# A change to a kernel

A Trainium2 kernel in Tile. Each change is traced through the code before it is run; then its result is given, and at the end why.

## The inputs

From the reference program:

~~~python
D_MODEL = 2048
BATCH = 1
SEQ = 256
DEPTH = 1
DEC_BATCH = 8
DEC_SEQ = 8
PAST_LEN = 2048
PAGE_SIZE = 128
MIX_WIDTH = D_MODEL
S5_WIDTH = MIX_WIDTH // 2
S5_GROUP = 16
S5_GROUPS = S5_WIDTH // S5_GROUP
S5_STATE = 64
HGRN_WIDTH = MIX_WIDTH - S5_WIDTH
HGRN_DK = 128
HGRN_DV = 128
HGRN_HEADS = HGRN_WIDTH // HGRN_DK
HGRN_CHUNK = 64
D_FF = 128 * ((8 * D_MODEL // 3 + 127) // 128)
IN_WIDTH = S5_WIDTH + 4 * HGRN_WIDTH
EPS = 1e-6
S5_DT_MIN = 1e-3
S5_DT_MAX = 1e-1
kernel_name = 'hymba_s5_hgrn2_macaron_decode_step'
_drawn_inputs = setup_inputs
def setup_inputs(seed: int = 0) -> dict:
    key = jax.random.key(seed)
    ks = jax.random.split(key, 32)
    f32 = jnp.float32
    nrm = lambda k, shape, s: jax.random.normal(k, shape, f32) * s
    G, N, Cg = S5_GROUPS, S5_STATE, S5_GROUP
    lam_im = (jnp.pi * jnp.arange(N, dtype=f32))[None, None, :] + nrm(ks[20], (DEPTH, G, N), 0.01)
    return {
        'x_prompt': nrm(ks[0], (BATCH, SEQ, D_MODEL), 1.0),
        'x_sample': nrm(ks[1], (DEC_BATCH, DEC_SEQ, D_MODEL), 1.0),
        'state_s5_re': nrm(ks[2], (DEPTH, DEC_BATCH, G, N), 0.3),
        'state_s5_im': nrm(ks[3], (DEPTH, DEC_BATCH, G, N), 0.3),
        'state_hgrn': nrm(ks[4], (DEPTH, DEC_BATCH, HGRN_HEADS, HGRN_DK, HGRN_DV), 0.5),
        'norm_pre': 1.0 + nrm(ks[5], (DEPTH, 3, D_MODEL), 0.02),
        'norm_post': 1.0 + nrm(ks[6], (DEPTH, 3, D_MODEL), 0.02),
        'ffn1_w_gate': nrm(ks[7], (DEPTH, D_MODEL, D_FF), D_MODEL ** -0.5),
        'ffn1_w_up': nrm(ks[8], (DEPTH, D_MODEL, D_FF), D_MODEL ** -0.5),
        'ffn1_w_down': nrm(ks[9], (DEPTH, D_FF, D_MODEL), D_FF ** -0.5),
        'ffn2_w_gate': nrm(ks[10], (DEPTH, D_MODEL, D_FF), D_MODEL ** -0.5),
        'ffn2_w_up': nrm(ks[11], (DEPTH, D_MODEL, D_FF), D_MODEL ** -0.5),
        'ffn2_w_down': nrm(ks[12], (DEPTH, D_FF, D_MODEL), D_FF ** -0.5),
        'w_in': nrm(ks[13], (DEPTH, D_MODEL, IN_WIDTH), D_MODEL ** -0.5),
        'w_out': nrm(ks[14], (DEPTH, MIX_WIDTH, D_MODEL), MIX_WIDTH ** -0.5),
        's5_lam_re': -0.5 + nrm(ks[15], (DEPTH, G, N), 0.01),
        's5_lam_im': lam_im,
        's5_log_dt': jax.random.uniform(ks[16], (DEPTH, G), f32,
                                        math.log(S5_DT_MIN), math.log(S5_DT_MAX)),
        's5_b_re': nrm(ks[17], (DEPTH, G, N, Cg), (2 * Cg) ** -0.5),
        's5_b_im': nrm(ks[18], (DEPTH, G, N, Cg), (2 * Cg) ** -0.5),
        's5_c_re': nrm(ks[19], (DEPTH, G, Cg, N), N ** -0.5),
        's5_c_im': nrm(ks[21], (DEPTH, G, Cg, N), N ** -0.5),
        's5_d': nrm(ks[22], (DEPTH, S5_WIDTH), 1.0),
        's5_w_glu': nrm(ks[23], (DEPTH, S5_WIDTH, S5_WIDTH), S5_WIDTH ** -0.5),
        's5_b_glu': nrm(ks[24], (DEPTH, S5_WIDTH), 0.01),
        'hgrn_lb': nrm(ks[25], (DEPTH, HGRN_WIDTH), 0.1),
        'hgrn_norm': 1.0 + nrm(ks[26], (DEPTH, HGRN_WIDTH), 0.02),
    }
def setup_inputs(seed=0):
    import zlib
    import numpy as np
    out = dict(_drawn_inputs(seed))
    spreads = {}
    factors = {'norm_post': 2.949, 's5_lam_re': 4.365, 's5_b_glu': 8.0, 'hgrn_norm': 4.708}
    for name, (base, spread) in spreads.items():
        noise = np.random.default_rng([zlib.crc32(name.encode()), seed]).standard_normal(out[name].shape)
        drawn = base * np.exp(spread * noise) if base else spread * noise
        out[name] = __import__('jax').numpy.asarray(drawn.astype(out[name].dtype))
    for name, factor in factors.items():
        out[name] = (out[name] * factor).astype(out[name].dtype)
    return out
~~~

## The kernel

This version passes the check below. Parts that the changes do not touch are left out, as marked.

~~~python
from itertools import groupby
import numpy as np
import concourse.bass as bass
from concourse import mybir
F32 = mybir.dt.float32
F32R = mybir.dt.float32r
I32 = mybir.dt.int32
AF = mybir.ActivationFunctionType
OP = mybir.AluOpType
D = 2048
KC = D // 128
T = 320
TP = 256
TS = T - TP
# ... lines 15 to 18 left out
EPS = 1e-6
HALF = 1024
LEAD = 3
RAW = 2
PAIR = 2
HOLD = 8
# ... lines 25 to 34 stand in the diff
TAKE = 2
# ... lines 36 to 42 stand in the diff
    units = []
    def wide(blocks):
        tiles = [(w, k, c, key, k == 0, k == KC - 1, ("xg", k)) for k in range(KC) for (w, c, key) in blocks]
        for i in range(0, len(tiles), 16):
            units.append(tiles[i:i + 16])
    def full(w, c, key):
        units.append([(w, k, c, key, k == 0, k == KC - 1, ("xg", k)) for k in range(KC)])
    def ffn(n):
        g, u, dn = f"ffn{n}_w_gate", f"ffn{n}_w_up", f"ffn{n}_w_down"
        starts = np.cumsum([0] + GROUPS).tolist()
        def down(gi):
            f0, nf = starts[gi], GROUPS[gi]
            per = 2 if nf > 4 else 4
            for j in range(0, KC, per):
                units.append([(dn, f0 + f, j + b, ("d", n, gi, j + b), f == 0, f == nf - 1, ("hid", n, f0 + f))
# ... lines 58 to 65 left out
    def mixer():
# ... lines 67 to 70 left out
        for hd in range(NH):
            for part in (2, 1, 3, 4):
                full(*z(8 * part + hd))
        def half(w, r0, n, key, rhs):
            for j in range(0, n, 2):
# ... lines 76 to 78 left out
                units.append([(w, r0 + k, j + b, (key, j + b), k == 0, k == 7, (rhs, k)) for b, k in order])
        half("s5_w_glu", 0, 8, "glu", "ys")
# ... lines 81 to 94 left out
class Build:
    def __init__(self, tc, a, units):
        self.tc, self.nc, self.a, self.units = tc, tc.nc, a, units
        self.side = []
# ... lines 99 to 102 left out
        self.heads = {}
        self.yo = []
        self.behind = []
        self.first = []
        self.scanning = False
        self.fill = []
        self.after = []
        self.late = []
    def blk(self, dt=F32, name="b"):
        return self.pblk.tile([128, T], dt, tag="blk", name=name)
    def psum(self, name="ps"):
        return self.pps.tile([128, 512], F32, tag="ps", name=name)
    def run(self, ctx):
# ... lines 116 to 118 left out
        self.pblk = pool("blk", bufs=BLK)
# ... lines 120 to 122 left out
        self.pone = pool("one", bufs=1)
        self.ptwo = pool("two", bufs=2)
        self.pps = pool("ps", bufs=8, space=bass.MemoryType.PSUM)
        self.pdram = pool("dram", bufs=1, space=bass.MemoryType.DRAM)
# ... lines 127 to 129 left out
    def setup(self):
# ... lines 131 to 136 left out
        self.d_s5 = c.tile([16, G], F32, name="d_s5")
# ... lines 138 to 140 left out
        self.ident = self.cst[:, 0:128]
# ... lines 142 to 147 left out
        nc.vector.memset(self.eps, EPS)
        self.dummy = c.tile([128, 1], F32, name="dummy")
        self.one = c.tile([128, 1], F32, name="one")
        nc.vector.memset(self.one, 1.0)
        nc.scalar.activation(self.dummy, self.one, AF.Silu)
# ... lines 153 to 159 stand in the diff
        self.keep_warm(WARM, self.att[0])
        self.keys = [c.tile([128, T], F32, name=f"keys{i}") for i in range(KEYS)]
        self.key_at = 0
        for t in self.keys:
            nc.gpsimd.memset(t, 0.0)
        self.hsp = [a["x"], self.pdram.tile([128, KC, T], F32, name="hsp1"),
                    self.pdram.tile([128, KC, T], F32, name="hsp2")]
        self.side.append(self.mixer_consts())
        self.side.append(self.s5_build())
    def keep_warm(self, n, x):
        ps = self.psum()[:, :160]
        for _ in range(n):
            self.nc.tensor.matmul(ps, x[:, 0:128], x[:, 0:160], start=True, stop=True)
    def mixer_consts(self):
        nc, a = self.nc, self.a
        yield from pause(12)
        nc.sync.dma_start(self.masks, a["masks"])
# ... lines 177 to 184 left out
        yield from self.exp(e, e, 8)
# ... lines 186 to 189 left out
    def stream(self):
        self.halves = []
        off = 0
        for tiles in self.units:
            n = len(tiles) * 128
            hn = len(tiles) // 2
            u = dict(off=off, n=n, raw=None)
            for s in range(2):
                self.halves.append((u, s * hn * 128, tiles[s * hn:(s + 1) * hn]))
            off += 128 * n
        self.split_at = 0
        self.todo = []
        self.h = [self.blk(name="h") for _ in range(KC)]
        take = lambda k: self.nc.sync.dma_start(self.h[k], self.hsp[0][:, k])
        take(0)
        self.load(self.halves[0][0], 4)
        take(1)
# ... lines 207 to 217 left out
        for _ in range(LEAD - 2):
# ... lines 219 to 236 left out
        self.side = [g for g in self.side if next(g, "end") != "end"]
# ... lines 238 to 245 left out
                                   bass.AP(tensor=w.tensor, offset=w.offset + u["off"] + o, ap=[[n, 128], [1, m]]))
# ... lines 247 to 297 left out
        self.after = []
    def flush(self):
        for _, hl, x, hh in self.late:
# ... lines 301 to 324 left out
        self.nc.scalar.activation(y, ps, AF.Abs_reciprocal_sqrt, scale=-1.0, bias=self.eps)
        self.nc.scalar.activation(q, y, AF.Square, scale=0.5 ** 0.5)
        return y, q
    def rsqrt_end(self, ps, y, name, r=None):
# ... lines 329 to 332 left out
        nc.vector.scalar_tensor_tensor(t, ps, EPS, q, op0=OP.subtract, op1=OP.mult)
# ... lines 334 to 344 left out
        ps = self.psum()[:, :T]
# ... lines 346 to 399 left out
    def accumulate(self, ps, j, first, last, n):
# ... lines 401 to 418 left out
        take = lambda: self.fill.pop(0)()()
# ... lines 420 to 457 left out
        nc.vector.tensor_tensor(t, ps, r, op=OP.mult)
# ... lines 459 to 464 left out
        nc.vector.tensor_tensor(u, ps, r, op=OP.mult)
# ... lines 466 to 478 left out
        nc.vector.tensor_scalar(t.bitcast(I32), q, 127.0, 8388608.0, op0=OP.add, op1=OP.mult)
# ... lines 480 to 507 left out
    def s5_build(self):
# ... lines 509 to 513 left out
        tt, ts, stt = nc.vector.tensor_tensor, nc.vector.tensor_scalar, nc.vector.scalar_tensor_tensor
# ... lines 515 to 517 left out
        par = self.blk(name="par")
# ... lines 519 to 526 left out
        tt(x1, lr, dt, op=OP.mult)
        tt(ang, li, dt, op=OP.mult)
# ... lines 529 to 532 left out
        tt(al, ang, ah, op=OP.subtract)
# ... lines 534 to 539 left out
        tt(v(e), by(x1), mt, op=OP.mult)
        tt(v(full), by(ang), mt, op=OP.mult)
        yield
        tt(v(fine), by(ah), mt, op=OP.mult)
        tt(v(rough), by(al), mt, op=OP.mult)
# ... lines 545 to 551 left out
        ar, ai = at[:, 0:64], at[:, 64:128]
        self.power = {}
        for m in (1, 4, 8, 16, 32):
            s8, mg = self.blk(name="s8"), self.blk(name="mg")
            m8 = [s8[:, 64 * i:64 * i + 64] for i in range(4)]
            for i, t in enumerate((x1, ang, ah, al)):
                ts(m8[i], t, float(m), None, op0=OP.mult)
            yield
            yield from self.exp(mg[:, :64], m8[0], 64)
            if m > 1:
                pt = self.pconst.tile([128, 128], F32, name=f"a{m}")
                out = self.power[m] = (pt[:, 0:64], pt[:, 64:128])
            else:
                out = (ar, ai)
            for y, ph in zip(out, (2, 3)):
                yield from self.sine(y, *m8[1:4], ph, 64, mg[:, :64])
# ... lines 568 to 573 left out
        ts(ar, ar, 1.0, None, op0=OP.subtract)
        tt(den, lr, lr, op=OP.mult)
        tt(t0, li, li, op=OP.mult)
        tt(den, den, t0, op=OP.add)
        nc.vector.reciprocal(den, den)
        yield
        tt(zr, ar, lr, op=OP.mult)
        tt(t0, ai, li, op=OP.mult)
        tt(zr, zr, t0, op=OP.add)
        tt(zr, zr, den, op=OP.mult)
        yield
        tt(zi, ai, lr, op=OP.mult)
        tt(t1, ar, li, op=OP.mult)
        tt(zi, zi, t1, op=OP.subtract)
        tt(zi, zi, den, op=OP.mult)
# ... lines 589 to 595 stand in the diff
                x = lambda t: v(t)[:, gl:gl + 4, None, :].to_broadcast([128, 4, n, 16])
                p = lambda t: t[:, 4 * quad:4 * quad + 4, 0:n, None].to_broadcast([128, 4, n, 16])
                tt(tmp, x(x1_), p(p1), op=OP.mult)
                tt(o, x(x2_), p(p2), op=OP.mult)
                tt(o, o, tmp, op=OP.add)
                yield
            yield from pause(2)
            ca4 = four(ca, 5)
            nc.sync.dma_start(self.md_c[:, 4 * quad:4 * quad + 4, :],
                              ca4[:, :, 1:5, :].rearrange("p g m c -> p g (m c)"))
            t = []
            def products():
                t.append(self.psum())
                for g in range(2):
                    nc.tensor.transpose(t[0][:, 128 * g:128 * g + 128], pb[:, 128 * g:128 * g + 128], self.ident)
                for g in range(4):
                    nc.tensor.matmul(t[0][0:16, 256 + 64 * g:320 + 64 * g], bs[:, 16 * (gl + g):16 * (gl + g) + 16],
                                     ca4[:, g, 0:4, :].rearrange("p m c -> p (m c)"), start=True, stop=True)
            def take():
                t.extend([self.blk(name="bc"), self.blk(name="kt")])
                nc.scalar.activation(t[1][:, :256], t[0][:, :256], AF.Copy)
                nc.scalar.activation(t[2][0:16, :256], t[0][0:16, 256:512], AF.Copy)
            if quad < G // 4 - HOLD:
                products()
                yield from pause(2)
                take()
            else:
                self.fill.append(lambda: products() or take)
                while not t:
                    yield
            bc, kt = t[1:]
            yield
            for g in range(4):
                d = kt[0:16, 64 * g:64 * g + 16]
                stt(d, self.ident[0:16, 0:16], self.d_s5[:, 4 * quad + g:4 * quad + g + 1], d, op0=OP.mult, op1=OP.add)
            yield from pause(2)
            nc.sync.dma_start(self.md_in[:, 2 * quad:2 * quad + 2, :].rearrange("p g n -> p (g n)"), bc[:, :256])
# ... lines 633 to 642 stand in the diff
            z = lambda t: t[:, g0:g0 + 16, None].to_broadcast([128, 16, 16])
            tt(v(b1), v(br), z(zr), op=OP.mult)
            tt(v(tm), v(bi), z(zi), op=OP.mult)
            tt(v(b1), v(b1), v(tm), op=OP.subtract)
            yield
            tt(v(b2), v(bi), z(zr), op=OP.mult)
            tt(v(tm), v(br), z(zi), op=OP.mult)
            tt(v(b2), v(b2), v(tm), op=OP.add)
            yield
            nc.scalar.activation(bs[0:64, :256], b1[0:64, :256], AF.Copy)
            nc.scalar.activation(bs[64:128, :256], b2[64:128, :256], AF.Copy)
            for t in (cr, ci):
                ts(t[:, :256], t[:, :256], self.sign, None, op0=OP.mult)
            yield
            for j in range(4):
                self.side.append(make(4 * q + j, 4 * j, b1, b2, bs, cr, ci))
                yield from pause(PAIR)
        while not self.scanning:
            yield
        kd = self.kd.rearrange("c (pair par) n -> c par pair n", par=2)
        for k in range(4):
            for par in range(2):
                r = 64 * par + 16 * (3 - k)
                nc.sync.dma_start(self.md_t[r:r + 16, :, 64 * par + 16 * k:64 * par + 64],
                                  kd[:, par, :, 0:64 - 16 * k])
            yield
    def out_z(self, ps, c):
# ... lines 670 to 677 stand in the diff
            token = lambda x: x.rearrange("p (i e k) -> p i e k", e=2, k=4)
            nc.vector.tensor_tensor(t.rearrange("p (k e i) -> p i e k", k=4, e=2), token(ps), token(r), op=OP.mult)
# ... lines 680 to 700 stand in the diff
            nc.sync.dma_start(m_in(b), self.md_in[:, 4 * b:4 * b + 4, :].rearrange("p g n -> p (g n)"))
        def load_out(b):
            m = mout[b] = [self.blk(name="mo")[:, :256] for _ in range(4)]
            for i in range(2):
                nc.sync.dma_start(m[i], self.md_c[:, 8 * b + 4 * i:8 * b + 4 * i + 4, :].rearrange("p g n -> p (g n)"))
                nc.sync.dma_start(m[2 + i],
                                  self.md_t[:, 4 * b + 2 * i:4 * b + 2 * i + 2, :].rearrange("p g n -> p (g n)"))
        def gather(b0):
            for b in range(b0, b0 + 4):
                nc.sync.dma_start(du[b], self.u.pop(b))
            yield
            src = du[b0:b0 + 4].rearrange("b (g par c) t -> c par (b g) t", par=2, c=16)
            for k in range(4):
                for par in range(2):
# ... lines 715 to 727 stand in the diff
                for g in range(4):
                    for par in range(2):
                        h = slice(64 * par, 64 * par + 64)
                        nc.tensor.matmul(ps[par][:, 80 * g:80 * g + 80], m_in(b)[h, 128 * g:128 * g + 128],
# ... lines 732 to 760 stand in the diff
            load_in(b)
        yield from gather(0)
        yield from pause(3)
        yield from inputs(0)
        while 7 not in self.u:
            yield
        yield
        yield from gather(4)
        yield from pause(3)
        yield from inputs(4)
        yield
        assert self.quads == G // 4
        self.scanning = True
        nc.gpsimd.memset(S[:, 0, :], 0.0)
# ... lines 775 to 801 stand in the diff
        load_out(1)
        cols = {}
        def columns(b):
            cols[b] = [self.blk(name="sc") for _ in range(2)]
# ... lines 806 to 820 stand in the diff
            ps, m, st = [self.psum() for _ in range(2)], mout.pop(b), cols.pop(b)
            for g in range(4):
                i, c = divmod(g, 2)
                o = ps[i][:, 160 * c:160 * c + 160]
                nc.tensor.matmul(o.rearrange("p (two j) -> p two j", two=2), m[2 + i][:, 128 * c:128 * c + 128],
                                 U[:, 4 * b + g:4 * b + g + 1, :].to_broadcast([128, 2, 2 * NJ]), start=True, stop=False)
                nc.tensor.matmul(o, m[i][:, 128 * c:128 * c + 128], st[i][:, 160 * c:160 * c + 160],
                                 start=False, stop=True)
# ... lines 829 to 835 stand in the diff
            for par in range(2):
                r = slice(64 * par, 64 * par + 64)
                self.nc.scalar.activation(U[r, 4 * b + 2 * i:4 * b + 2 * i + 2, :],
                                          ps[i][r, :T].rearrange("p (c two j) -> p two c j", two=2, j=2 * NJ)[:, par], AF.Copy)
        if b % 4 == 3:
            self.side.append(self.s5_scatter(b - 3, U, dy))
    def s5_scatter(self, b0, U, dy):
        nc = self.nc
        yield
        to = dy.rearrange("k (pair par) c j -> k par c pair j", par=2)
        for k in range(4):
            for par in range(2):
                r = 64 * par + 16 * k
                nc.sync.dma_start(to[k, par, :, 4 * b0:4 * b0 + 16], U[r:r + 16, 4 * b0:4 * b0 + 16, :])
# ... lines 850 to 856 stand in the diff
        for b in range(b0, b0 + 4):
            nc.scalar.activation(y[b], y[b], AF.Gelu_apprx_tanh)
        for b in range(b0, b0 + 4):
            if b % 2 == 0:
                yield
            self.ys[b] = y[b]
            self.split_act(("ys", b), y[b])
    def out_glu(self, ps, j):
        nc = self.nc
        sg, y = self.blk(name="sg"), self.blk(name="yg")
        nc.scalar.activation(sg, ps, AF.Sigmoid, bias=self.b_glu(j))
        step = lambda x: x.rearrange("p (k e i) -> p k e i", k=4, e=2)
        nc.vector.tensor_tensor(y.rearrange("p (i e k) -> p k e i", k=4, e=2), step(self.ys[j]), step(sg), op=OP.mult)
# ... lines 870 to 876 left out
    def out_wa(self, ps, j):
        if j == 0:
            self.side.append(self.split_heads())
        self.accumulate(ps, j, True, False, 1)
    def out_wb(self, ps, j):
        self.accumulate(ps, j, False, True, 1)
    def head(self, hd):
# ... lines 884 to 890 stand in the diff
        while "q" not in z:
            yield
        q = z["q"]
        A = self.att[hd % 2]
# ... lines 895 to 901 stand in the diff
            sides = lambda t: t[:, :n].rearrange("p (b two h) -> p b two h", two=2, h=h)
            if i % 2 == 0:
                qt[i // 2] = self.blk(name="qp")
            qp[h] = qt[i // 2][:, 160 * (i % 2):160 * (i % 2) + n // 2]
            tt(flat(qp[h], h), sides(q)[:, :, 1, :], sides(P)[:, :, 1, :], op=OP.mult)
            if 1 < h <= 16:
                ks[h] = self.keys[self.key_at % len(self.keys)]
                self.key_at += 1
                tt(sides(ks[h])[:, :, 0, :], sides(k)[:, :, 0, :], sides(Sf)[:, :, 0, :], op=OP.mult)
            elif h > 16:
                if h != 64:
# ... lines 913 to 969 stand in the diff
                nc.tensor.transpose(ps[:, 128 * t:128 * t + 128], src[:, 128 * t:128 * t + 128], self.ident)
# ... lines 971 to 978 stand in the diff
            nc.sync.dma_start(x["s0"], a["hgrn_0"][:, hd])
        def ends():
            x["qs"] = x["kc"][:, 256:320]
            tt(x["qs"], q[:, TP:], P[:, TP:], op=OP.mult)
            x["kt"] = self.blk(name="kt")
            tt(x["kt"], k, Sf, op=OP.mult)
            x["tot"] = self.ptwo.tile([128, 8], F32, tag="tot", name="tot")
            act(x["tot"], P[:, TP:].rearrange("p (b t) -> p b t", t=8)[:, :, 7], AF.Copy)
        def batches():
# ... lines 988 to 1001 stand in the diff
                mm(po[:, 256 + 8 * b:264 + 8 * b], s0[:, b], x["qs"][:, 8 * b:8 * b + 8], start=False, stop=b == 7)
        def states():
            st = x.setdefault("st", [None, None, None])
            st[2] = self.psum()
            kt, v = x["kt"], x["v"]
            for t in range(2):
                mm(st[2][:, 0:128], kt[t], v[t], start=t == 0, stop=t == 1)
        def prompt_states():
            x["sp"] = self.blk(name="sp")
            act(x["sp"][:, 0:128], x["st"][2][:, 0:128], AF.Copy)
            x["st"][2] = None
            nc.sync.dma_start(a["hgrn_p"][:, hd], x["sp"][:, 0:128])
        def sample_states(t):
            ps = x.setdefault("st", [None, None, None])[t] = self.psum()
            mm(ps, x["kt"][2][32 * t:32 * t + 32], x["vb"][32 * t:32 * t + 32].rearrange("p b v -> p (b v)"),
               start=True, stop=True)
        def held_states(t):
            sample_states(t)
            def copies():
                e = [self.blk(name="st")[:, :256] for _ in range(2)]
                for i in range(2):
                    act(e[i], x["st"][t][:, 256 * i:256 * i + 256], AF.Copy)
                x["held", t] = e
            return copies
        def decay():
            for b in range(8):
                act(x["s0"][:, b], x["s0"][:, b], AF.Identity, scale=x["tot"][:, b:b + 1])
# ... lines 1029 to 1035 left out
        def held_new_states(t):
            for i in range(2):
                s2 = x["s0"][:, 4 * t + 2 * i:4 * t + 2 * i + 2].rearrange("p b v -> p (b v)")
                tt(s2, s2, x["held", t][i], op=OP.add)
        def mean():
            x["ms"] = self.psum()[:, :T]
# ... lines 1042 to 1064 left out
        for t in range(2):
# ... lines 1066 to 1068 left out
            else:
                steps.append((10 + LAG, lambda t=t: self.fill.append(lambda: held_states(t))))
        steps.sort(key=lambda p: p[0])
        x["t"] = 0
        def first():
# ... lines 1074 to 1078 left out
        self.first.append(first())
# ... lines 1080 to 1089 left out
        if hd >= NH - 2:
            for t in range(2):
                while ("held", t) not in x:
# ... lines 1093 to 1096 left out
def pause(n):
    for _ in range(n):
        yield
def constants():
    cst = np.zeros((128, 400), np.float32)
    cst[:, 0:128] = np.eye(128)
    cst[:, 128:256] = -1.0 / D
    cst[:, 256:384] = -1.0 / 128
    cst[:, 384:389] = np.arange(5)
    low, high = slice(0, 64), slice(64, 128)
    cst[low, 393], cst[high, 393] = np.pi / 2, 0
    cst[low, 394], cst[high, 394] = np.pi, np.pi / 2
# ... lines 1109 to 1122 stand in the diff
    f = np.ascontiguousarray
    cols = lambda v: v.reshape(-1, 128).T
    x = np.concatenate([inp["x_prompt"].reshape(TP, D), inp["x_sample"].reshape(TS, D)], 0)
    A = {"x": f(x.T.reshape(KC, 128, T).transpose(1, 0, 2))}
    names = ["ffn1_w_gate", "ffn1_w_up", "ffn1_w_down", "ffn2_w_gate", "ffn2_w_up", "ffn2_w_down",
             "w_in", "w_out", "s5_w_glu"]
    A["w"] = pack_weights(units, {n: inp[n][0] for n in names})
    A["vecs"] = f(np.concatenate([cols(inp[n]) for n in ("norm_pre", "norm_post", "s5_b_glu", "hgrn_lb",
                                                        "hgrn_norm")], 1))
    A["d_s5"] = f(inp["s5_d"].reshape(G, 16).T)
    twice = lambda v: np.concatenate([v, v], 0)
    lam = [inp["s5_lam_re"][0].T, inp["s5_lam_im"][0].T, np.broadcast_to(inp["s5_log_dt"][0], (64, G))]
    A["lam"] = f(twice(np.concatenate(lam, 1)))
    by_state = [inp["s5_b_re"][0].transpose(1, 0, 2), inp["s5_b_im"][0].transpose(1, 0, 2),
                inp["s5_c_re"][0].transpose(2, 0, 1), inp["s5_c_im"][0].transpose(2, 0, 1)]
    A["bc"] = f(twice(np.stack([v.reshape(64, G * 16) for v in by_state], 1)))
    A["s5_0"] = f(np.concatenate([inp["state_s5_re"][0].transpose(2, 0, 1), inp["state_s5_im"][0].transpose(2, 0, 1)], 0))
    A["hgrn_0"] = f(inp["state_hgrn"][0].transpose(2, 1, 0, 3))
    A.update(constants())
    return A
OUT = {"y": (128, KC, T), "s5p": (128, G), "s5s": (128, 8, G), "hgrn_p": (128, NH, 128), "hgrn_s": (128, NH, 8, 128)}
def results(r):
    f = np.ascontiguousarray
    y = r["y"].transpose(2, 1, 0).reshape(T, D)
    p, s = r["s5p"], r["s5s"]
    return (f(y[:TP]).reshape(1, TP, D), f(y[TP:]).reshape(8, 8, D),
            f(p[:64].T)[None, None], f(p[64:].T)[None, None],
# ... lines 1150 to 1152 left out
def build(nc, tc, A, O):
    from contextlib import ExitStack
    with ExitStack() as ctx:
        Build(tc, {**A, **O}, plan()).run(ctx)
def kernel(**inputs):
    import concourse.bacc as bacc
    import concourse.tile as tile
    from concourse.bass_utils import run_bass_kernel_spmd
    A = arrays(inputs, plan())
# ... lines 1162 to 1168 left out
~~~

## The check

Each version is built for the chip and then run in the instruction-level simulator with its race detector on. The run must end, and the outputs must be finite and agree with the reference within bounds. A version can fail by a data race, a semaphore race, a deadlock, NaN or inf, wrong values, a read of memory that it has not written, or a refusal by the build. The simulator fills memory that was never written with NaN and refuses most reads of bytes that still belong to an earlier tile. Tile gives a tile its slot at its first write; tiles of one tag take their slots in the order in which the code first writes them, while other ready work may be reordered; a deadlock over slots is found when the kernel is built. The race detector takes semaphore waits and drains, with what follows from them, as order. Queue order serves between TensorE's matmuls and transposes, except in the row-tile case below; on another engine it does not order a compute instruction's write after an earlier compute instruction's read, whatever the distance. It also counts as data races, when nothing orders them, two engines on one PSUM bank and 32-partition quadrant, reads included; two matmuls from different row tiles of one tiling mode into one bank and quadrant; and two Pool instructions in which different Q7 cores both read or both write the same 16 partitions, the cores being counted from each operand's start partition. A wait on an engine's compute instruction covers its earlier compute instructions. Most reads of SBUF or PSUM bytes last written under another tensor's name are refused, padding included.

## Change 1, to the kernel above

~~~diff
--- before.py
+++ after.py
@@ -25,10 +25,10 @@
 FILL = (4, 7, 0)
 NOW = 4
 WARM = 7
-WAY = (0, 1, 3, 4, 6, 7, 9, 11, 13, 15)
+WAY = (1, 3, 4, 6, 7, 9, 11, 13, 15)
 BYPE = len(WAY)
 BYPOOL = (2, 5, 8, 10, 12, 14)
-BLK = 80
+BLK = 66
 KEYS = 4
 LAG = 2
 WAIT = 5
@@ -36,7 +36,9 @@
 NH = 8
 G = 64
 NJ = 40
-LEVELS = (1, 2, 4, 8, 16, 32, 64)
+MASKS = {1: 0, 2: 160, 4: 320, 8: 480, 16: 608}
+DIAG = 736
+MINE = DIAG + 320
 MAGIC = 12582912.0
 PI = 3.14159265358979323846
 def plan():
@@ -153,7 +155,7 @@
         for n in (0, 2):
             v = self.vecs[:, 48 + 16 * n:64 + 16 * n]
             nc.vector.tensor_scalar(v, v, 0.5, None, op0=OP.mult)
-        self.masks = c.tile([128, 8 * 128 + 4], I32, name="masks")
+        self.masks = c.tile([128, MINE + 4], I32, name="masks")
         self.att = [c.tile([128, 448], F32, name=f"att{i}") for i in range(2)]
         for t in self.att:
             nc.gpsimd.memset(t, 0.0)
@@ -589,7 +591,8 @@
         yield
         def make(quad, gl, b1, b2, bs, cr, ci):
             v = lambda t: t[:, :256].rearrange("p (g c) -> p g c", c=16)
-            pb, ca = self.blk(name="pb"), self.blk(name="ca")
+            ca = self.blk(name="ca")
+            pb = self.blk(name="pb") if quad < G // 4 - HOLD else held[:, 256 * (quad % 8):256 * (quad % 8) + 256]
             four = lambda t, n: t[:, :4 * n * 16].rearrange("p (g m c) -> p g m c", g=4, c=16)
             for out, n, x1_, x2_ in ((pb, 4, b1, b2), (ca, 5, cr, ci)):
                 o, tmp = four(out, n), four(self.blk(name="tmp"), n)
@@ -633,10 +636,13 @@
             nc.sync.dma_start(self.kd[:, 4 * quad:4 * quad + 4, :].rearrange("c g n -> c (g n)"), kt[0:16, :256])
             self.quads += 1
         self.quads = 0
+        held = self.pone.tile([128, 8 * T], F32, tag="U", name="held")
         for q in range(4):
             g0 = 16 * q
             v = lambda t: t[:, :256].rearrange("p (g c) -> p g c", c=16)
-            br, bi, b1, b2, bs, cr, ci, tm = (self.blk(name="bt") for _ in range(8))
+            br, bi, bs, tm = (self.blk(name="bt") for _ in range(4))
+            keep = [self.pone.tile([128, 640], F32, tag=f"vf{2 * (q % 2) + i}", name="bt") for i in range(2)]
+            b1, b2, cr, ci = (t[:, 256 * i:256 * i + 256] for t in keep for i in range(2))
             for i, t in enumerate((br, bi, cr, ci)):
                 nc.sync.dma_start(t[:, :256], a["bc"][:, i, 256 * q:256 * q + 256])
             yield from pause(4)
@@ -670,8 +676,10 @@
         nc = self.nc
         r = self.prenorm_r()
         part, i = divmod(c, 8)
-        t = self.blk(name="z")
+        t = self.blk(name="z") if part != 2 else None
         if part == 0:
+            if i == 1:
+                self.by_token(r)
             if i == 0:
                 self.u = {}
                 self.behind.append(self.s5())
@@ -680,21 +688,37 @@
             self.u[i] = t
             return
         if part == 2:
-            self.heads[i] = {}
+            sp = self.ptwo.tile([128, 2 * T], F32, tag="SP", name="SP")
+            t = sp[:, T:]
+            self.heads[i] = {"SP": sp}
             self.side.append(self.head(i))
-        nc.vector.tensor_tensor(t, ps, r, op=OP.mult)
+        if part == 3:
+            nc.scalar.activation(t, ps, AF.Copy)
+        else:
+            nc.vector.tensor_tensor(t, ps, r, op=OP.mult)
         if part in (1, 4):
             nc.scalar.activation(t, t, AF.Silu)
         if part == 2:
             nc.scalar.activation(t, t, AF.Sigmoid)
         self.heads[i][" qfvg"[part]] = t
+    def by_token(self, r):
+        ps = self.psum()
+        for i, n in enumerate((128, 128, 64)):
+            self.nc.tensor.matmul(ps[0:n, i:i + 1], r[:, 128 * i:128 * i + n], self.ident[:, 0:1], start=True, stop=True)
+        self.r_tok = self.pone.tile([128, 3], F32, name="r_tok")
+        def take():
+            for i, n in ((2, 128), (1, 64)):
+                j = slice(0, 2) if n == 128 else slice(2, 3)
+                self.nc.scalar.activation(self.r_tok[0:n, j], ps[0:n, j], AF.Copy)
+            yield
+        self.side.append(take())
     def s5(self):
         nc, a = self.nc, self.a
         tt = nc.vector.tensor_tensor
         du = self.pdram.tile([8, 128, T], F32, name="du")
         big = self.pbig.tile([128, 2, NJ, G], F32, tag="big", name="vs")
         S, V = big[:, 0], big[:, 1]
-        U = self.pone.tile([128, G // 2, 2 * NJ], F32, name="U")
+        U = self.pone.tile([128, G // 2, 2 * NJ], F32, tag="U", name="U")
         first, mout = {}, {}
         m_in = lambda b: S.rearrange("p j g -> p (j g)")[:, 512 * (b % 4):512 * (b % 4) + 512]
         def load_in(b):
@@ -715,13 +739,15 @@
                     r = 64 * par + 16 * (3 - k)
                     nc.sync.dma_start(U[r:r + 16, 4 * b0:4 * b0 + 16, :], src[:, par, :, 80 * k:80 * k + 80])
         def take_in(b, ps):
-            x = first[b] = self.blk(name="vf")
+            if b % 2 == 0:
+                first[b // 2] = self.pone.tile([128, NJ, 16], F32, tag=f"vf{b // 2}", name="vf")
+            x = first[b // 2][:, :, 8 * (b % 2):8 * (b % 2) + 8]
             for par in range(2):
                 src = ps[par][:, :T].rearrange("p (g e i) -> p g e i", e=2, i=NJ)
-                nc.scalar.activation(x.rearrange("p (i g par) -> p par g i", g=4, par=2)[:, par], src[:, :, 0], AF.Copy)
+                nc.scalar.activation(x.rearrange("p i (g par) -> p par g i", g=4, par=2)[:, par], src[:, :, 0], AF.Copy)
                 nc.scalar.activation(V[:, :, 8 * b + par:8 * b + 8:2].rearrange("p i g -> p g i"), src[:, :, 1], AF.Copy)
         def block(t, b):
-            return t[:, :, 8 * b:8 * b + 8]
+            return t[:, :, 16 * b:16 * b + 16]
         def inputs(b0):
             for b in range(b0, b0 + 4):
                 ps = [self.psum() for _ in range(2)]
@@ -732,29 +758,30 @@
                                          U[h, 4 * b + g, :], start=True, stop=True)
                 if b + 4 < 8:
                     load_in(b + 4)
-                if b > b0:
-                    blockwise(b - 1, block(V, b - 1), None)
                 yield
                 take_in(b, ps)
-            yield
-            blockwise(b, block(V, b), None)
+                if b == b0 + 2:
+                    yield from blockwise(b // 2 - 1, block(V, b // 2 - 1), None)
+            yield
+            yield from blockwise(b // 2, block(V, b // 2), None)
         def blockwise(b, out, state):
-            x = first[b].rearrange("p (i g) -> p i g", i=NJ)
+            x = first[b]
             x, v = (x, out) if state is None else (state, x)
-            w = self.blk(name="w5").rearrange("p (i g) -> p i g", i=NJ)
-            ar, ai = (t[:, None, 8 * b:8 * b + 8].to_broadcast([128, NJ, 8]) for t in self.power[4])
-            recur(out, x, v, w, ar, ai)
+            w = tmp(10).rearrange("p j g -> p (j g)").rearrange("p (i g) -> p i g", i=NJ)
+            ar, ai = (t[:, None, 16 * b:16 * b + 16].to_broadcast([128, NJ, 16]) for t in self.power[4])
+            yield from recur(out, x, v, w, ar, ai)
         def recur(out, x, v, w, ar, ai):
             lo, hi = slice(0, 64), slice(64, 128)
             tt(w[lo], x[hi], ai[hi], op=OP.mult)
             tt(w[hi], x[lo], ai[lo], op=OP.mult)
+            yield
             tt(w, w, v, op=OP.add)
             tt(out, x, ar, op=OP.mult)
             tt(out, out, w, op=OP.add)
         def advance(m, out, x, v, w, n):
-            recur(out, x, v, w, *(t[:, None, :].to_broadcast([128, n, G]) for t in self.power[m]))
+            return recur(out, x, v, w, *(t[:, None, :].to_broadcast([128, n, G]) for t in self.power[m]))
         def tmp(n):
-            return self.blk(name="w5")[:, :n * G].rearrange("p (j g) -> p j g", g=G)
+            return self.pone.tile([128, 640], F32, tag="w5", name="w5")[:, :n * G].rearrange("p (j g) -> p j g", g=G)
         while len(self.u) < 4:
             yield
         for b in range(4):
@@ -775,27 +802,26 @@
         nc.sync.dma_start(S[:, 32:40, :], a["s5_0"])
         every = lambda t, s, j, n: t[:, s * j:s * (j + n)].rearrange("p (j s) g -> p j s g", s=s)
         for s, m in ((2, 8), (4, 16)):
-            for j in range(0, 32 // s, 4):
-                v = every(V, s, j, 4)
-                advance(m, v[:, :, s - 1], v[:, :, s // 2 - 1], v[:, :, s - 1], tmp(4), 4)
+            for j in range(0, 32 // s, 8):
+                v = every(V, s, j, 8)
+                yield from advance(m, v[:, :, s - 1], v[:, :, s // 2 - 1], v[:, :, s - 1], tmp(8), 8)
                 yield
         fin = self.pone.tile([128, 1, G], F32, name="fin")
         for j in range(8):
-            advance(32, S[:, 4 * j + 4:4 * j + 5] if j < 7 else fin, S[:, 4 * j:4 * j + 1], V[:, 4 * j + 3:4 * j + 4],
-                    tmp(1), 1)
-            yield
+            for _ in advance(32, S[:, 4 * j + 4:4 * j + 5] if j < 7 else fin, S[:, 4 * j:4 * j + 1], V[:, 4 * j + 3:4 * j + 4],
+                    tmp(1), 1):
+                pass
+            if j % 2:
+                yield
         nc.sync.dma_start(a["s5p"], fin[:, 0])
         for s, m in ((4, 16), (2, 8)):
-            for j in range(0, 32 // s, 4):
-                x, v = every(S, s, j, 4), every(V, s, j, 4)
-                advance(m, x[:, :, s // 2], x[:, :, 0], v[:, :, s // 2 - 1], tmp(4), 4)
+            for j in range(0, 32 // s, 8):
+                x, v = every(S, s, j, 8), every(V, s, j, 8)
+                yield from advance(m, x[:, :, s // 2], x[:, :, 0], v[:, :, s // 2 - 1], tmp(8), 8)
                 yield
-        for q in range(2):
-            o = tmp(4)
-            j0 = 32 + 4 * q
-            advance(8, o, S[:, j0:j0 + 4], V[:, j0:j0 + 4], tmp(4), 4)
-            yield
-            nc.sync.dma_start(a["s5s"][:, 4 * q:4 * q + 4, :], o)
+        yield from advance(8, V[:, 32:40], S[:, 32:40], V[:, 32:40], tmp(8), 8)
+        nc.sync.dma_start(a["s5s"], V[:, 32:40])
+        yield
         dy = self.pdram.tile([4, G, 16, 2 * NJ], F32, name="dy")
         self.ys = {}
         load_out(0)
@@ -806,15 +832,18 @@
             for i in range(2):
                 nc.scalar.activation(cols[b][i].rearrange("p (g e j) -> p e j g", e=2, j=NJ),
                                      big[:, :, :, 8 * b + 4 * i:8 * b + 4 * i + 4], AF.Copy)
-        for b in range(2):
-            yield
-            blockwise(b, block(V, b), block(S, b))
-            if b == 0:
-                columns(0)
+        def ahead():
+            for c in range(4):
+                yield from blockwise(c, block(V, c), block(S, c))
+                yield
+        more = ahead()
+        for _ in range(2):
+            yield
+            next(more)
+        columns(0)
         for b in range(8):
             yield
-            if b + 2 < 8:
-                blockwise(b + 2, block(V, b + 2), block(S, b + 2))
+            next(more, None)
             if b + 1 < 8:
                 columns(b + 1)
             yield
@@ -829,7 +858,6 @@
             if b + 2 < 8:
                 load_out(b + 2)
             self.side.append(self.s5_take(b, ps, U, dy))
-            del first[b]
     def s5_take(self, b, ps, U, dy):
         yield
         for i in range(2):
@@ -850,7 +878,9 @@
         yield
         y = {}
         for b in range(b0, b0 + 4):
-            y[b] = self.blk(name="ys")
+            if b % 2 == 0:
+                two = self.pone.tile([128, 2 * T], F32, tag=f"vf{b // 2}", name="ys")
+            y[b] = two[:, T * (b % 2):T * (b % 2) + T]
             nc.sync.dma_start(y[b].rearrange("p (k j) -> p k j", j=2 * NJ),
                               dy[:, 8 * b:8 * b + 8].rearrange("k g c j -> (g c) k j"))
         yield from pause(2)
@@ -884,7 +914,8 @@
         nc, a, z = self.nc, self.a, self.heads[hd]
         tt, ts, stt = nc.vector.tensor_tensor, nc.vector.tensor_scalar, nc.vector.scalar_tensor_tensor
         act, mm, cp = nc.scalar.activation, nc.tensor.matmul, nc.vector.copy_predicated
-        P, k, Sf = z["f"], self.blk(name="k"), self.blk(name="Sf")
+        SP, k = z["SP"], self.blk(name="k")
+        Sf, P = SP[:, :T], SP[:, T:]
         nc.gpsimd.memset(Sf, 1.0)
         act(P, P, AF.Identity, scale=self.oml[:, hd:hd + 1], bias=self.lb[:, hd:hd + 1])
         act(k, P, AF.Identity, scale=-1.0, bias=self.one)
@@ -895,7 +926,8 @@
         qp, ks, qt, pa, x = {}, {1: k}, {}, {}, {}
         right = lambda t, h: t.rearrange("p (b two h) -> p b two h", two=2, h=h)[:, :, 1, :]
         flat = lambda t, h: t.rearrange("p (b h) -> p b h", h=h)
-        diag = self.masks[:, 896:1024]
+        def seg(off, *dims):
+            return bass.AP(tensor=SP.tensor, offset=SP.offset + off, ap=[list(SP.ap[0])] + [list(d) for d in dims])
         def level(i):
             h = 1 << i
             n = T if h <= 4 else TP
@@ -913,57 +945,53 @@
                     x["kc"] = self.blk(name="kc")
                 ks[h] = x["kc"][:, 128 * (h == 64):128 * (h == 64) + 128]
                 tt(flat(ks[h], h), sides(k)[:, :, 0, :], sides(Sf)[:, :, 0, :], op=OP.mult)
-            last = lambda t, s: sides(t)[:, :, s, h - 1:h].to_broadcast([128, n // (2 * h), h])
-            tt(sides(Sf)[:, :, 0, :], sides(Sf)[:, :, 0, :], last(P, 1), op=OP.mult)
-            if h < 128:
-                tt(sides(P)[:, :, 1, :], sides(P)[:, :, 1, :], last(P, 0), op=OP.mult)
+            if h == 128:
+                act(Sf[:, :128], Sf[:, :128], AF.Identity, scale=P[:, 255:256])
+                return
+            both = seg(0, [T + h, 2], [2 * h, n // (2 * h)], [1, h])
+            tt(both, both, seg(T + 2 * h - 1, [-h, 2], [2 * h, n // (2 * h)], [0, h]), op=OP.mult)
         def pairs(i):
             ps = pa[i] = self.psum()
             for j in (0, 1):
-                h = 4 ** i << j
+                h, c = 4 ** i << j, place(i, j)
                 if h == 128:
-                    mm(ps[:, 128:256], ks[h], qp[h], start=True, stop=True)
+                    mm(ps[:, c:c + 128], ks[h], qp[h], start=True, stop=True)
                     continue
                 if h >= 32:
                     for b in range(TP // (2 * h)):
-                        p, c = (2 * h * b) % 128, 128 * j + h * b
-                        if h == 32:
-                            c = 128 * j + 32 * (b // 2)
-                        mm(ps[p:p + h, c:c + h], ks[h][:, h * b:h * b + h], qp[h][:, h * b:h * b + h],
+                        p = (2 * h * b) % 128
+                        o = c + (32 * (b // 2) if h == 32 else h * b)
+                        mm(ps[p:p + h, o:o + h], ks[h][:, h * b:h * b + h], qp[h][:, h * b:h * b + h],
                            start=True, stop=True)
                     continue
                 for t in range(2):
-                    mm(ps[:, 128 * j + 64 * t:128 * j + 64 * t + 64], ks[h][:, 128 * t:128 * t + 128],
+                    mm(ps[:, c + 64 * t:c + 64 * t + 64], ks[h][:, 128 * t:128 * t + 128],
                        qp[h][:, 64 * t:64 * t + 64], start=True, stop=True)
                 if h <= 4:
-                    mm(ps[0:64, 256 + 32 * j:288 + 32 * j], ks[h][:, TP:], qp[h][:, 128:160], start=True, stop=True)
-            if i == 3:
+                    mm(ps[0:64, c + 128:c + 160], ks[h][:, TP:], qp[h][:, 128:160], start=True, stop=True)
+            if i == 2:
                 for t in range(2):
-                    mm(ps[:, 256 + 128 * t:384 + 128 * t], k[:, 128 * t:128 * t + 128], q[:, 128 * t:128 * t + 128],
+                    mm(ps[:, 128 * t:128 * t + 128], k[:, 128 * t:128 * t + 128], q[:, 128 * t:128 * t + 128],
                        start=True, stop=True)
-            if i == 2:
                 mm(ps[0:64, 256:320], k[:, TP:], q[:, TP:], start=True, stop=True)
+        def place(i, j):
+            return (0, 160) [j] if i < 2 else (320, 448)[j] if i == 2 else 128 * j
         def take(i):
             ps = pa.pop(i)
             for j in (0, 1):
-                h = 4 ** i << j
+                h, c = 4 ** i << j, place(i, j)
                 if h == 128:
-                    act(A[:, 256:384], ps[:, 128:256], AF.Copy)
+                    act(A[:, 320:448], ps[:, c:c + 128], AF.Copy)
                     continue
                 if h >= 32:
                     for p in range(0, 128, 2 * h):
                         act(A[p:p + h, 0:256].rearrange("p (t c) -> p t c", t=2)[:, :, p + h:p + 2 * h],
-                            flat(ps[p:p + h, 128 * j:128 * j + 2 * h], h), AF.Copy)
+                            flat(ps[p:p + h, c:c + 2 * h], h), AF.Copy)
                     continue
-                m = self.masks[:, 128 * (2 * i + j):128 * (2 * i + j) + 128]
-                cp(right(A[:, 0:256], h), flat(m, h), flat(ps[:, 128 * j:128 * j + 128], h))
-                if h <= 4:
-                    cp(right(A[0:64, 384:448], h), flat(m[0:64, 0:32], h), flat(ps[0:64, 256 + 32 * j:288 + 32 * j], h))
-            if i == 3:
-                for t in range(2):
-                    cp(A[:, 128 * t:128 * t + 128], diag, ps[:, 256 + 128 * t:384 + 128 * t])
+                n = 160 if h <= 4 else 128
+                cp(right(A[:, 0:2 * n], h), flat(self.masks[:, MASKS[h]:MASKS[h] + n], h), flat(ps[:, c:c + n], h))
             if i == 2:
-                cp(A[0:64, 384:448], diag[0:64, 0:64], ps[0:64, 256:320])
+                cp(A[:, 0:320], self.masks[:, DIAG:DIAG + 320], ps[:, 0:320])
         def turn(name, src):
             ps = x[name] = self.psum()
             for t in range(2):
@@ -971,8 +999,13 @@
             nc.tensor.transpose(ps[0:64, 256:384], src[:, TP:], self.ident)
         def turned(name):
             ps, t, s = x[name], self.blk(name="tok"), self.blk(name="toks")
-            act(t[:, :256], ps[:, :256], AF.Copy)
-            act(s[0:64, :128], ps[0:64, 256:384], AF.Copy)
+            if name == "v":
+                for i in range(2):
+                    act(t[:, 128 * i:128 * i + 128], ps[:, 128 * i:128 * i + 128], AF.Identity, scale=self.r_tok[:, i:i + 1])
+                act(s[0:64, :128], ps[0:64, 256:384], AF.Identity, scale=self.r_tok[0:64, 2:3])
+            else:
+                act(t[:, :256], ps[:, :256], AF.Copy)
+                act(s[0:64, :128], ps[0:64, 256:384], AF.Copy)
             x[name] = (t[:, 0:128], t[:, 128:256], s[0:64, :128])
         def load():
             x["s0"] = self.ptwo.tile([128, 8, 128], F32, tag="s0", name="s0")
@@ -988,14 +1021,14 @@
             x["vb"] = self.ptwo.tile([64, 4, 128], F32, tag="vb", name="vb")
             for b in range(4):
                 act(x["vb"][:, b], x["v"][2], AF.Identity,
-                    scale=self.masks[0:64, 1024 + b:1025 + b].bitcast(F32))
+                    scale=self.masks[0:64, MINE + b:MINE + 1 + b].bitcast(F32))
         def outputs():
             po, s0, v = self.psum()[:, :T], x["s0"], x["v"]
             x["o"] = po
             mm(po[:, 0:128], v[0], A[:, 0:128], start=True, stop=True)
-            mm(po[:, 128:256], v[0], A[:, 256:384], start=True, stop=False)
+            mm(po[:, 128:256], v[0], A[:, 320:448], start=True, stop=False)
             mm(po[:, 128:256], v[1], A[:, 128:256], start=False, stop=True)
-            mm(po[:, 256:320], v[2], A[0:64, 384:448], start=True, stop=False)
+            mm(po[:, 256:320], v[2], A[0:64, 256:320], start=True, stop=False)
         def from_states():
             po, s0 = x["o"], x["s0"]
             for b in range(8):
@@ -1109,14 +1142,18 @@
     cst[:, 395] = np.pi / 2
     cst[low, 397], cst[high, 397] = 1, -1
     s = np.arange(128)[:, None]
-    masks = np.zeros((128, 1028), np.int32)
-    for i, h in enumerate(LEVELS):
-        t = np.arange(128).reshape(-1, 2, h)[:, 1].reshape(-1)
-        m = (s // h) % 2 == 0
-        m = m & (s // (2 * h) == t // (2 * h))
-        masks[:, 128 * i:128 * i + 128] = np.concatenate([m, m], 1)
-    masks[:, 896:1024] = np.eye(128)
-    masks[:, 1024:1028] = (s % 32 // 8 == np.arange(4)).astype(np.float32).view(np.int32)
+    masks = np.zeros((128, MINE + 4), np.int32)
+    for h, o in MASKS.items():
+        t = (np.arange(64) // h * 2 + 1) * h + np.arange(64) % h
+        m = s // (2 * h) == t // (2 * h)
+        m = m & (s // h % 2 == 0)
+        masks[:, o:o + 128] = np.concatenate([m, m], 1)
+        if h <= 4:
+            masks[:64, o + 128:o + 160] = m[:64, :32]
+    eye = np.eye(128)
+    masks[:, DIAG:DIAG + 256] = np.concatenate([eye, eye], 1)
+    masks[:64, DIAG + 256:DIAG + 320] = eye[:64, :64]
+    masks[:, MINE:] = (s % 32 // 8 == np.arange(4)).astype(np.float32).view(np.int32)
     return {"cst": cst, "masks": masks}
 def arrays(inp, units):
     inp = {n: np.asarray(v) for n, v in inp.items()}
~~~

### Trace

1. Hunks in order.
- `WAY` loses entry 0, `BYPE` 10 → 9; `BLK` 80 → 66 slots of tag `blk`.
- `MASKS`, `DIAG` = 736, `MINE` = 1056; `masks` tile [128, 1060].
- `make`: `pb` of quads 8..15 becomes a slice of `held` (pool `one`, tag `U`, [128, 2560]).
- `s5_build`: `b1, b2, cr, ci` move into `keep` tiles, tags `vf0..vf3`, one slot each.
- `out_z`: part 2 writes `SP[:, T:]` (pool `two`); part 3 is an unscaled `Copy`; `by_token` builds `r_tok` from one PSUM tile.
- `s5`: `U` gets tag `U`; `first` uses tags `vf*`; `blockwise` covers 16 groups; `recur` becomes a generator; `tmp` is tag `w5`, one slot; `s5s` leaves from `V[:, 32:40]`; new `ahead()`.
- `s5_scatter`: `ys` on tags `vf*`.
- `head`: merged `seg` multiply, new PSUM columns, new `A` columns, merged `cp`, `r_tok` scale on `v`.
- `constants`: new mask layout.

2. `seg`, with T = 320. `both` starts at offset 0 (Sf left sides) and 320+h (P right sides). The multiplier starts at 320+2h−1 (old `last(P,1)`) and 320+h−1 (old `last(P,0)`). The element 320+2h−1 is also written by this instruction: is it read first? Dim 1 runs the Sf half first, so that read precedes the P half. The P half reads only left sides, which are unwritten. For h=128, `scale=P[:, 255:256]` equals the old `last(P,1)`. The values match.

3. PSUM columns in `pairs`.
- i=0, 1: c = 0 and 160; samples (h ≤ 4) at c+128..c+160; the top is 320 or 288.
- i=2: h=16 writes 320..448; h=32 writes 448..512 at p = 0, 64; the diagonal writes 0..256; the sample diagonal writes 256..320. All disjoint, within 512.
- i=3: h=64 writes 0..128, h=128 writes 128..256, and `take` reads the same c.

4. Merged `cp`. For h=1, n=160: `flat(ps[:, c:c + n], h)` reads `ps[:, 0:160]` on all 128 partitions. Columns 128..160 are written only by `mm(ps[0:64, c + 128:c + 160], ...)`. Partitions 64..127 of those columns get no write from this tile. The old code read `ps[0:64, 256 + 32 * j:...]` only, so the read is new. The same holds for j=1 (288..320), for h=4, and for `cp(A[:, 0:320], ..., ps[:, 0:320])`, where 256..320 is written on `ps[0:64]` only. The mask is zero there (`masks[:64, o + 128:o + 160]` alone is set), so no such value lands in `A`. Does a false predicate remove the read? The Trainium skill does not say; the operand's access pattern names the bytes regardless. The `ps` tag has 8 slots that every weight matmul fills over [128, 320], and `keep_warm` and the FFN precede the mixer, so those bytes were last written by an earlier tile. All such tiles carry the name `ps`, but the check also refuses most reads of bytes that still belong to an earlier tile. This is a stale read at `take(0)` of head 0, on every schedule that reaches it.

5. `A` layout and masks. Prompt diagonal blocks sit at 0..256, samples at 256..320, h=128 at 320..448, and `outputs` reads exactly these. Mask offsets 0, 160, 320, 480, 608, 736, 1056 follow from the widths 160, 160, 160, 128, 128, 320. For h=1, `t` = 1, 3, 5, …, the old right-side positions. The layout is consistent.

6. `by_token`. The matmul gives out[m] = r[0, 128i+m], shapes [128,1], [128,1], [64,1]. Each `start=True` clears bits, not data, and nothing accumulates. `take` reads `ps[0:128, 0:2]` and `ps[0:64, 2:3]`, all written; `turned` reads `r_tok[0:64, 2:3]`, written. It is issued at c=1, before part 3 in the printed order. Whether `r` is equal on all partitions is decided in lines left out.

7. Tag `U`. `held` is 10240 B per partition, `U` is 32×80×4 = 10240 B. Slices `256 * (quad % 8)` for quads 8..15 end at 2048 ≤ 2560, disjoint. `U`'s first write in `gather(0)` waits for the transposes that read `held`, which `self.fill` issues. Do all of them precede the gather in code? The draining of `fill` is mostly left out; `assert self.quads == G // 4` comes only after `inputs(4)`. A slot deadlock stays possible but is not shown.

8. Tags `vf*`. q=0 holds `vf0, vf1`, q=1 `vf2, vf3`, q=2 reuses `vf0, vf1`. Its DMA of `cr` waits for the products of quads 0..3 on VectorE. Those makes start 2 ticks apart and do their six product rounds early; q=1 spends about 14 ticks in between. The readers therefore precede the q=2 write in code. `first[c]` follows q=2 and q=3, whose `b1, b2, cr, ci` are read last in the product loop, not in the held part. `ys` for b0=0 takes `vf0, vf1` after `first[0], first[1]` end, which step 10 places at b ≤ 3. `ys` for b0=4 follows `first[3]`. No cycle appears in the printed lines.

9. `inputs(0)`: at b=2, `blockwise(0)` reads `first[0]`, filled at b=0, 1; after the loop b=3 gives `blockwise(1)`. `inputs(4)` gives 2 and 3. Each `w5` tile is read last by `tt(out, out, w)` before the next is written, since only `s5` uses it. In the `s5s` step, `w += v` reads V before `out` overwrites it. Correct.

10. `ahead()`. Each c takes two `next` calls: the first stops at the yield inside `recur`, the second finishes the block. Two calls complete c=0, then `columns(0)`. Calls in the loop: b=0 is call 3 (half of c=1), `columns(1)` needs groups 8..16, c=0, done. b=1 is call 4, c=1 done, `columns(2)` needs c=1. b=3 is call 6, c=2 done, `columns(4)`. b=5 is call 8, c=3 done, `columns(6)`. Every read follows its block.

11. Space per partition. Freed: 14×1280 = 17920 B. Added: `vf` 4×2560 = 10240, `w5` 2560, `SP` 2×2560 = 5120, `masks` 128, `r_tok` at most 128 padded, at most about 18.2 KB. Net growth is at most 256 B; the total cannot be formed. Whether 66 `blk` slots suffice, and how `WAY` is used without entry 0, is decided in lines left out.

12. Weighing. A slot deadlock (steps 7, 11) or a space refusal would come at build time, but neither follows from printed lines. The read in step 4 is certain once head 0 runs: `cp` names `ps[64:128, 128:160]`, which no matmul of that tile writes. Its consequence is less sure, since the mask is zero there and the earlier tiles share the name `ps`; if the simulator tolerates either, the remaining steps point to a pass. The forecast is a refused read of another tile's PSUM bytes.

Verdict before the run: it reads memory that it has not written, or goes out of bounds (chance of passing: 40 in 100).

### Result

The version read memory that it had not written, or went out of bounds.

~~~text
RuntimeError: Attempt to read data for psum tensor ps_10488 (id: 224) accessed memory that's potentially conflicting with
  - ps_10272 (line 116, 
~~~

## Trying a fix

Step 4 found it: ps_10488, likely the tile of `take(0)`, still holds ps_10272's bytes under the merged `cp` reads; the message is cut. A repair must write partitions 64..127 of both sample blocks and of the sample diagonal. Duplicate matmuls do so and keep the merge.

~~~diff
--- before.py
+++ after.py
@@ -969,10 +969,12 @@
                        qp[h][:, 64 * t:64 * t + 64], start=True, stop=True)
                 if h <= 4:
-                    mm(ps[0:64, c + 128:c + 160], ks[h][:, TP:], qp[h][:, 128:160], start=True, stop=True)
+                    for p in (0, 64):
+                        mm(ps[p:p + 64, c + 128:c + 160], ks[h][:, TP:], qp[h][:, 128:160], start=True, stop=True)
             if i == 2:
                 for t in range(2):
                     mm(ps[:, 128 * t:128 * t + 128], k[:, 128 * t:128 * t + 128], q[:, 128 * t:128 * t + 128],
                        start=True, stop=True)
-                mm(ps[0:64, 256:320], k[:, TP:], q[:, TP:], start=True, stop=True)
+                for p in (0, 64):
+                    mm(ps[p:p + 64, 256:320], k[:, TP:], q[:, TP:], start=True, stop=True)
         def place(i, j):
             return (0, 160) [j] if i < 2 else (320, 448)[j] if i == 2 else 128 * j
~~~

Every byte that the merged copies name is now written by a matmul of the same tile. The lower copy is finite, and the zero mask keeps it out of `A`. The added matmuls contract over all 128 partitions, so they share a row tile with their neighbours, and nothing accumulates in these blocks. No slot or space is added. The remaining risk is a second fault behind this one, in the scan or in `r_tok`. Chance of passing: 82 in 100.

The patched version passed the check.

The run confirms that the added matmuls satisfy the written-bytes rule and that the values agree with the reference within bounds; the patched version was not run on a chip. The patch removes the refused read and keeps every merged `cp`. By the code `A` gets the same values with and without the added matmuls, because the mask is zero there, so the patch only quiets the check. It costs four extra matmuls per head, for h = 1, 2 and 4 and the sample diagonal. A repair need not write partitions 64..127, as the text before the patch says it must: the other place to mend is `take`, by splitting each such `cp` and reading the samples on `ps[0:64]`.

## Why change 1 failed

The check refuses most reads of bytes that still belong to an earlier tile, and it judges a `cp` by all that its source names, whatever the mask holds. Before the change, separate copies read the sample columns and the sample diagonal on `ps[0:64]` only, the partitions that the matmuls wrote.

By the code the masks are zero on the other partitions, so no stale value is selected into `A`; likely only the checker objects (not run on a chip).

The trace in hindsight. Step 4 decided it, by setting the 64-partition write against the 128-partition read. One detail of step 8 is false: the product loop of `make` has two rounds, for `pb` and `ca`, of three `tt` each, so six instructions and not six rounds; the order that the step draws from it does not suffer.

The first result settles the doubts of steps 4 and 12: neither a zero mask nor the shared name `ps` excuses the read. The build accepted the kernel, so the slot deadlocks of steps 7, 8 and 11 and the space refusal did not occur. Steps 6, 7, 8 and 11 rested on left-out lines. The first run stopped at the read; the patched version passed with the arithmetic of steps 2, 5, 6, 9 and 10 unchanged, so its values agree within the bounds of the check.

To carry over. When predicated copies out of PSUM are merged into one wider instruction, compare the partitions and columns of the new source with what that tile's matmuls write. A zero mask does not remove the read for the check.
